# A change to a kernel

A Trainium2 kernel in raw Bass. Each change is traced through the code before it is run; then its result is given, and at the end why.

## The inputs

From the reference program:

~~~python
D_MODEL = 2048
BATCH = 1
SEQ = 256
DEPTH = 2
N_EVEN = (DEPTH + 1) // 2
N_ODD = DEPTH // 2
D_HY = D_MODEL // 2
D_SC = D_MODEL // 2
HY_STREAMS = 3
SC_STREAMS = 3
D_IN = HY_STREAMS * D_HY + SC_STREAMS * D_SC
SHORT_W = 3
FILTER_BANDS = 16
EMB_DIM = 1 + 2 * FILTER_BANDS
FILTER_HIDDEN = 64
DECAY_TARGET = 1e-2
FAST_DECAY_PCT = 0.3
SLOW_DECAY_PCT = 1.5
POOL_WINDOWS = (2, 4, 8, 16)
N_POOL_GROUPS = len(POOL_WINDOWS)
D_POOL_G = D_MODEL // N_POOL_GROUPS
D_FF = 4 * D_MODEL
NORM_EPS = 1e-6
DEPTH_2 = 1
MEM_LEN = 256
EPS = 1e-6
Q_BLOCK = 128
NEG_BIG = 1e9
MLA_HEADS = 8
MLA_NOPE = 128
MLA_ROPE = 64
MLA_V = 128
MLA_Q_RANK = 512
MLA_KV_RANK = 512
ROPE_THETA = 10000.0
NSA_HEADS = 4
NSA_DK = 192
NSA_DV = 128
CMP_LEN = 32
CMP_STRIDE = 16
SLC_LEN = 64
SLC_TOPN = 16
WIN = 512
MEM_HEADS = 4
MEM_DH = 128
MLA_WIDTH = MLA_HEADS * MLA_V
NSA_WIDTH = NSA_HEADS * NSA_DV
MEM_WIDTH = MEM_HEADS * MEM_DH
MIX_WIDTH = MLA_WIDTH + NSA_WIDTH + MEM_WIDTH
def setup_inputs(seed=0):
    out = dict(first_inputs(seed))
    for name, value in second_inputs(seed + 1).items():
        if name != "x":
            out[name + "_2"] = value
    return out
def setup_inputs(seed=0):
    import zlib
    import numpy as np
    out = dict(_drawn_inputs(seed))
    spreads = {}
    factors = {'mem_2': 4.235,
     'norm_g_2': 8.0,
     'q_norm_g_2': 8.0,
     'kv_norm_g_2': 26.039,
     'cmp_pe_k_2': 153.062,
     'cmp_pe_v_2': 200.0,
     'cmp_w1k_2': 8.0,
     'cmp_w2k_2': 8.0,
     'mem_norm_g_2': 8.0,
     'w_mem_kv_2': 4.011,
     'final_norm_g_2': 177.197}
    for name, (base, spread) in spreads.items():
        noise = np.random.default_rng([zlib.crc32(name.encode()), seed]).standard_normal(out[name].shape)
        drawn = base * np.exp(spread * noise) if base else spread * noise
        out[name] = __import__('jax').numpy.asarray(drawn.astype(out[name].dtype))
    for name, factor in factors.items():
        out[name] = (out[name] * factor).astype(out[name].dtype)
    return out
~~~

## The kernel

This version passes the check below. Parts that the changes do not touch are left out, as marked.

~~~python
import math
from contextlib import ExitStack
import numpy as np
import concourse.bass as bass
from concourse import mybir
T, D = 256, 2048
def shape_constants():
    f = np.arange(256)
    s = np.arange(256)
    th = np.pi * (2 * f[None, :] + 1) * s[:, None] / 512.0
    par = np.concatenate([s[0::2], s[1::2]])
    C, S = np.cos(th)[par, 0:128], -np.sin(th)[par, 0:128]
# ... lines 13 to 29 left out
    keep = u <= p + 128
# ... lines 31 to 38 left out
    def rows(a):
        a = np.asarray(a, np.float32)
        return np.ascontiguousarray(a.reshape(2, 128, -1).transpose(1, 0, 2).reshape(128, -1))
    return {
# ... lines 43 to 46 left out
        "c_pool": np.concatenate([rows(a) for a in pool], 1),
        "c_rope": np.concatenate([rows(np.cos(ra)), rows(np.sin(ra))], 1),
        "c_mask": np.ascontiguousarray(np.concatenate(masks, 1).astype(np.float32)),
        "c_cmp": rows(cb),
        "c_km": rows(kc),
# ... lines 52 to 71 left out
HEAD_ORDER = [8, 9, 10, 11, 0, 1, 2, 3, 12, 13, 14, 15, 4, 5, 6, 7]
Z_ORDER = [8, 9, 10, 11, 2, 3, 4, 5, 6, 7, 0, 1]
def laid_out(i):
# ... lines 75 to 104 left out
    o["w_o2"] = tile_w(np.concatenate([wo[128 * h:128 * h + 128] for h in HEAD_ORDER], 0), 512)
# ... lines 106 to 117 left out
    o["rows"] = np.stack([g[0, 1], g[0, 3], i["pool_scale"][0], g[1, 1], g[1, 3], i["final_norm_g_2"]], 0)
    o["w_f1"], o["w_f2"] = i["hy_filt_w1"][0], i["hy_filt_w2"][0]
    o["w_f3"] = np.concatenate([i["hy_filt_w3"][0], i["hy_filt_b3"]], 0)
    o["hy_bias"] = i["hy_bias"]
    return o
f32, f32r = mybir.dt.float32, mybir.dt.float32r
# ... lines 124 to 130 stand in the diff
FIRST = 3
BEHIND = 3
WHOLE = "w_ck", "w_cv"
NE = 6
TWO_PI_A, TWO_PI_B, MAGIC = 6.28125, 2 * math.pi - 6.28125, 12582912.0
def v3(ap, k):
    return ap.rearrange("p (k n) -> p k n", k=k)
class Memory:
    def __init__(self, nc, ctx):
# ... lines 140 to 151 left out
        self.R_g, self.R_gr = both("R_g", 4096)
        self.R_s, self.R_sr = both("R_s", 4096)
# ... lines 154 to 158 left out
        self.half = sb("half", 2)
        self.STAT = sb("STAT", 256)
        self.P = [ctx.enter_context(nc.psum_tensor(f"P{i}", [128, 512], f32)) for i in range(8)]
        R_h, R_f, R_fr, R_m, R_mr, R_g, R_s, cols, st = (
            self.R_h, self.R_f, self.R_fr, self.R_m, self.R_mr, self.R_g, self.R_s, self.cols, self.st)
        self.HH, self.HL = v3(R_h[:, 0:4096], 16), v3(R_h[:, 4096:8192], 16)
        self.GA = [lambda c, n=n: cols[:, 16 * n + c:16 * n + c + 1] for n in range(6)]
        self.M = v3(R_m[:, :], 2)
        self.SUMA = st[:, 8:16].rearrange("p (t g) -> p t g", t=2)
# ... lines 168 to 170 left out
        self.R1, self.R2, self.R3, self.R4 = st[:, 26:28], st[:, 28:30], st[:, 6:8], st[:, 30:32]
        self.XT = v3(R_g[:, :], 16)
        self.f_emb, self.f_w1, self.f_w2 = R_s[0:33, 2048:2304], R_s[0:33, 2304:2368], R_s[0:64, 2368:2432]
        self.f_a, self.f_b = v3(R_f[:, 0:2048], 2), v3(R_f[:, 2048:4096], 2)
        self.f_win, self.f_w3 = v3(R_f[:, 4096:6144], 2), R_f[0:65, 6144:8192]
        self.f_h1, self.f_h2 = R_s[0:64, 2432:2688], R_s[0:65, 2688:2944]
        self.f_t, self.f_u = R_s[0:64, 2944:3200], R_s[0:64, 3200:3456]
        self.brow = R_m[0:1, 0:1024]
        self.cB1, self.cB2, self.cFR = (cols[0:64, 224 + k:225 + k] for k in range(3))
        self.DFT = v3(R_s[:, 0:256], 2), v3(R_s[:, 256:512], 2)
        self.IC, self.IS = v3(R_s[:, 512:768], 2), v3(R_s[:, 768:1024], 2)
        self.Kr, self.Ki = v3(R_m[:, 0:2048], 2), v3(R_m[:, 2048:4096], 2)
        self.MH, self.ML = v3(R_fr[:, 0:4096], 16), v3(R_fr[:, 4096:8192], 16)
        self.G0, self.G1 = v3(R_g[:, 0:2048], 8), v3(R_g[:, 2048:4096], 8)
# ... lines 185 to 190 left out
        self.VT = [R_g[:, 512 * k:512 * k + 512] for k in range(4)]
# ... lines 192 to 196 left out
        self.chains = {0: self.chain, 1: self.chain,
                       2: [R_g[:, 2048:4096], R_f[:, 2048:4096], R_s[:, 0:2048], R_f[:, 4096:6144]]}
        self.first_raw = R_f[:, 0:2048]
        self.gain_row = R_f[:, 4096:6144]
        self.SH = [None, v3(R_sr[:, 0:1024], 8), v3(R_gr[:, 2048:3072], 8), self.HH[:, 0:8, 128:256], v3(R_gr[:, 0:1024], 8)]
        self.SL = [None, v3(R_sr[:, 1024:2048], 8), v3(R_gr[:, 3072:4096], 8), self.HL[:, 0:8, 128:256], v3(R_gr[:, 1024:2048], 8)]
        self.S_sum = [None] + [v3(R_m[:, 1024 * n:1024 * n + 1024], 8) for n in (0, 1, 3, 2)]
        self.mem_rows = R_s[:, 2048:4096]
        self.kT_mem, self.v_mem = v3(R_s[:, 2048:3072], 4), v3(R_s[:, 3072:4096], 2)
        self.mem_t = v3(R_s[:, :], 16)
        self.pool_c = v3(R_s[:, 0:2048], 8)
# ... lines 208 to 213 left out
        self.VM = v3(R_g[:, 0:2048], 2)
        self.QR = v3(R_g[:, 2048:3072], 4)
        self.KPE = R_g[:, 3072:3328]
        self.VS, self.VW = v3(R_g[:, 3328:3584], 2), v3(R_g[:, 3584:3840], 2)
        self.GATE = R_g[:, 3840:3864].rearrange("p (t g) -> p t g", t=2)
        self.CB = R_g[:, 3864:3984].rearrange("p (t h c) -> p t h c", t=2, h=4)
        self.CMK = R_g[:, 3984:4096]
        self.QNSA = v3(R_s[:, 0:1536], 6)
        self.KCA, self.KCB = R_s[:, 0:256], R_s[:, 256:512]
        self.kp_t = [R_s[:, 512 + 128 * t:640 + 128 * t] for t in range(2)]
        self.kc_t = [R_s[:, 768 + 128 * t:896 + 128 * t] for t in range(2)]
        self.qr_t = v3(R_g[:, 0:1024], 2)
# ... lines 226 to 241 left out
        self.CMAX, self.CSUM = cols[:, 232:240], cols[:, 240:248]
        self.QM = v3(R_f[:, 1024:2048], 4)
        self.MASK = v3(R_f[:, 2048:3328], 5)
        self.ACC = v3(R_f[:, 4096:5120], 2)
        self.OH0, self.OL0 = v3(R_fr[:, 6144:7168], 4), v3(R_fr[:, 7168:8192], 4)
# ... lines 247 to 253 stand in the diff
        return self.STAT[:, 8 * (n % 32):8 * (n % 32) + 8]
class Counts:
    def __init__(self, sems):
        self.sems, self.value, self.at = sems, {}, {}
    def restart(self):
# ... lines 259 to 269 left out
class Engine:
# ... lines 271 to 275 left out
    def wait_ge(self, *names):
        for name in names:
            if isinstance(name, list):
                self.wait_ge(*name)
            elif name is not None and self.live:
# ... lines 281 to 291 left out
    accumulate = blocks = centre = cmp_keys = cmp_out = cmp_ready = cmp_softmax = cmp_sum = cmp_take = cmp_turned = cmp_values = \
        cmp_values_out = cols_ready = compress = copy_out = copy_turned = double = filter_hidden = filter_out = \
        filter_sums = final_row = final_scale = finish = first_load = first_table = gate = \
        gated_silu = gated_v = gates = half_dft = half_silu = halved_rstd = halves = head_columns = inverse = key_tails = load_piece = load_tile = \
        masked_exp = memory_out = mla_out = nsa_out = ones_row = pair_scores = plain_exp = plain_parts = pool_scale = pool_windows = \
        product = norm_mean = norm_part = norm_whole = norm_root = relu_square = residual = rope = rope_keys = scale = scaled_parts = scores = side_load = side_taps = sine = sine_of = \
        split_high = split_low = square_sum = store = tile_sum = chain_load = chain_add = combine = operand_sum = times_row = times_row_apart = pads = group_sums = tail_keys = tail_rows = turn = v_times_k = values = warm = y_back = idle
class Pe(Engine):
# ... lines 300 to 303 left out
    def product(self, o, h, l, wh, wl, j, k, first, end, x_ready, free, *done):
        self.wait_ge(x_ready)
        self.wait_ge(("low", j, k))
        if first:
            self.wait_ge(free)
        self.mm(o, h, wh, first, False)
# ... lines 310 to 431 left out
class Act(Engine):
# ... lines 433 to 453 left out
    def square_sum(self, src, dst, o, ready, free, done, **scale):
        self.wait_ge(ready)
        self.wait_ge(free)
        self.e.activation(dst, src, ACT.Square, accum_out=o, **scale).then_inc(*self.inc("act_done", done))
# ... lines 458 to 466 left out
        for z, dst, w, bias, free in zip(zs, dsts, ws, biases, frees):
# ... lines 468 to 473 left out
    def copy_out(self, dst, src, ready, free, done, **scale):
        self.wait_ge(ready)
        self.wait_ge(free)
        self.copy(dst, src, done, **scale)
# ... lines 478 to 486 left out
        self.e.activation(o, src, ACT.Tanh, scale=0.5).then_inc(*self.inc("act_done", (done, "tanh")))
# ... lines 488 to 490 left out
        self.e.activation(o, src, ACT.Tanh, scale=rh).then_inc(*self.inc("act_done", (done, "tanh")))
# ... lines 492 to 508 left out
        self.copy(xs, xs, done, scale=r)
# ... lines 510 to 513 left out
class Dve(Engine):
# ... lines 515 to 519 left out
        op1, done = (op1_done[0], op1_done[1:]) if s1 is not None else (None, op1_done)
# ... lines 521 to 524 left out
    def split_low(self, k, d, hi, raw, low, ready, free, *lows):
        self.wait_ge(("high", k, d))
        self.e.tensor_tensor(low, raw, hi.bitcast(f32), ALU.subtract).then_inc(*self.inc("low_made", *lows))
# ... lines 528 to 531 left out
    def halves(self, done):
        self.e.memset(self.m.half[:, :], -0.5).then_inc(*self.inc("dve_done", done))
# ... lines 534 to 540 left out
    def norm_mean(self, s, y, hf, sums, dim, ready, half_ready, done):
        self.wait_ge(ready)
        if sums.shape[2] > 1:
            self.e.tensor_reduce(s, sums, AX.X, ALU.add).then_inc(*self.inc("dve_done"))
# ... lines 545 to 548 left out
    def norm_part(self, part, sums, dim, ready, done):
        self.wait_ge(ready)
        self.e.tensor_reduce(part, sums, AX.X, ALU.add).then_inc(*self.inc("dve_done"))
# ... lines 552 to 566 left out
    def times_row(self, dst, src, row, ready, done):
        self.wait_ge(ready)
        self.tt(dst, src, row, ALU.mult, done)
# ... lines 570 to 609 left out
    def side_taps(self, zs, dsts, ws, done):
        self.wait_ge((done, "centre"))
        for d, (z, dst, w) in enumerate(zip(zs, dsts, ws)):
            self.stt(dst[:, 1:256], z[:, 0:255], w[0], dst[:, 1:256], ALU.mult, ALU.add, (done, "left", d))
        for d, (z, dst, w) in enumerate(zip(zs, dsts, ws)):
            self.wait_ge((done, "left", d))
# ... lines 616 to 625 left out
    def v_times_k(self, fc, g, ks, ready, free, before, done):
# ... lines 627 to 638 left out
        else:
# ... lines 640 to 645 left out
            self.wait_ge(before)
# ... lines 647 to 662 left out
    def operand_sum(self, o, a, rest, ready, done):
        self.wait_ge(ready)
        for n, (q, op) in enumerate(rest):
            if n:
                self.wait_ge(self.own)
            self.tt(o, o if n else a, q, op, *([done] if n == len(rest) - 1 else []))
# ... lines 669 to 763 left out
    def nsa_out(self, acc, o, s, w, gate, first, ready, before, done):
# ... lines 765 to 767 left out
        self.wait_ge(before)
# ... lines 769 to 778 left out
        for rows in (slice(0, 64), slice(64, 128)):
# ... lines 780 to 820 left out
    def final_row(self, xs, r, row, ready, done):
        self.wait_ge(ready)
        self.stt(xs, xs, r, row, ALU.mult, ALU.mult, done)
class Pool(Engine):
# ... lines 825 to 838 left out
    def side_load(self, sem, o, i, free, done):
        self.wait_ge(free)
        self.e.dma_start(o, i).then_inc(*self.landed(sem, done))
# ... lines 842 to 864 left out
        self.first, self.second, self.parts = first, None, None
# ... lines 866 to 868 left out
def conduct(E, plan, listing):
    m, a, P, EV = E.m, E.a, E.m.P, E.m.EV
    serial = [0]
    def mark(what):
        serial[0] += 1
        return what, serial[0]
# ... lines 875 to 877 left out
    def load_ahead(n=None):
        while at_["load"] < min(len(plan), n or len(plan)) and not listing:
            k = at_["load"]
            name, i, parts, c, kind, more, l, o = plan[k]
# ... lines 882 to 888 left out
    def split_part(k, d, n, low_apart=False):
        name, _, parts, c, kind, more, l, o = plan[k]
# ... lines 891 to 898 left out
        free = None
# ... lines 900 to 954 left out
    def take(name, i=None, kind="load", more=None):
# ... lines 956 to 972 left out
        _, _, parts, c, _, _, l, o = plan[j]
# ... lines 974 to 976 left out
    def release(j, done, hold=False, between=None):
# ... lines 978 to 985 left out
    bank_free, bank_held = [[] for _ in range(8)], set()
# ... lines 987 to 991 left out
    def bank(hold=False):
# ... lines 993 to 1011 left out
    later, extra = [], []
    def nop():
# ... lines 1014 to 1023 left out
    def flush():
        while later:
            later.pop(0)()
    def flush_all():
        while later or extra:
            step()
    def gemm(name, xh, xl, x_names, nk, c, k0=0, steps=1, hold=False, lead=False, tail=False, late=False, behind=4, begun=None):
# ... lines 1031 to 1037 left out
        done, last_products = [None, None], []
        def product(q, j, wh, wl, k, t):
            kk = k0 + 4 * q + k
            while x_names[kk] is None or (isinstance(x_names[kk], list) and x_names[kk][t] is None):
# ... lines 1042 to 1076 left out
    def half_product(name, b, x, ready, tiles, end, onto, aside=nop):
        for n, tile in enumerate(tiles):
# ... lines 1079 to 1082 left out
            for k in range(4):
                kk = 4 * n + k
                while ready(kk) is None:
# ... lines 1086 to 1088 left out
                E.product(P[b][:, :], h, l, wh[:, k, :], wl[:, k, :], j, k, onto is None and n == k == 0, n == 1 and k == 3,
# ... lines 1090 to 1094 left out
    def plain_parts(h, l, p, ready):
        done = mark("parts")
        E.plain_parts(h, l, p, ready, done)
        return done
    def scaled_parts(h, l, p, gains, ready):
        done = mark("parts")
# ... lines 1101 to 1107 stand in the diff
            b, done = bank(), mark("turn")
            E.turn([P[b][:, 256 * d + 128 * t:256 * d + 128 * t + 128] for d in range(2) for t in range(2)],
                   [src(t, c + d) for d in range(2) for t in range(2)], src_names[c // 4], bank_free[b], done)
            place[c] = b, done
            return done
        def end(c, after=None):
            b, turned = place[c]
            p = v3(P[b][:, :], 2)
            ready = [turned, th_free, after]
            if gain is None:
                done = plain_parts(th[:, c:c + 2, :], tl[:, c:c + 2, :], p, ready)
# ... lines 1119 to 1124 stand in the diff
    def in_columns(src, ready, th, tl, gain, c, names):
        names[c], _ = scaled_parts(th[:, c:c + 1, :], tl[:, c:c + 1, :], src.unsqueeze(1), [gain(c)], ready)
    def all_of(parts):
        for turn, _ in parts:
            turn()
        for _, end in parts:
            end()
# ... lines 1132 to 1134 left out
    def rstd(sums, dim, o, ready, t=None, between=nop):
        s, y, u, hf = m.st[:, 0:2], m.st[:, 2:4], m.st[:, 4:6], m.half[:, :]
        if t is not None:
            sums = sums[:, t:t + 1, :]
            s, y, u, hf, o = (q[:, t:t + 1] for q in (s, y, u, hf, o))
        done = mark("rstd")
        E.norm_mean(s, y, hf, sums, dim, ready, half_m, done)
# ... lines 1142 to 1144 left out
    def square_sum(src, o, ready, **scale):
        k, done = ev(), mark("squares")
        E.square_sum(src, EV[k][:, 0:src.shape[1]], o, ready, ev_free[k], done, **scale)
        ev_free[k] = [done]
        return done
    def evac(banks, ready, c=512, scale=m.R1, scale_m=None):
        ks, ms = [], []
        for t in range(2):
            k, done = ev(hold=True), mark("evacuated")
            E.copy_out(EV[k][:, 0:c], P[banks[t]][:, 0:c], [ready, scale_m], ev_free[k], done, scale=scale[:, t:t + 1])
# ... lines 1155 to 1159 left out
        b, done = bank(), mark("turn")
# ... lines 1161 to 1167 left out
    def side_load(sem, o, i, *free):
        done = mark("side load")
        E.side_load(sem, o, i, list(free), done)
        return done
    def load_row(n, slot, *free):
        return side_load(f"row{slot}", m.R_g[:, 2048 * slot:2048 * slot + 2048], a["rows"][n].partition_broadcast(128), *free)
    def x_columns(res, th, tl, gain, filler=None):
        start, get, out_of, squares_of, gained, apart, last_products = res
        x_names, r = [[None, None] for _ in range(4)], []
        names, parts = columns(lambda t, c: m.X[:, t, 128 * c:128 * c + 128], x_names, 16, th, tl, gain)
        sums = []
# ... lines 1179 to 1181 left out
        def squares(gs, end=False):
            for g in gs:
                sums.extend(square_sum(m.piece(t, g), m.SUMB[:, t, g:g + 1], list(x_names[g])) for t in range(2))
            if end:
                r.append(rstd(m.SUMB, D, m.R1, sums))
        def pieces(g):
            both_of(parts[2 * g])
            both_of(parts[2 * g + 1])
        def early(t):
# ... lines 1191 to 1196 left out
            ts = slice(128 * t, 128 * t + 128)
            def end(c, b, turned):
                q = slice(c, c + 2)
                done, each = scaled_parts(th[:, q, ts], tl[:, q, ts], v3(P[b][:, 0:256], 2), [gain(c), gain(c + 1)], turned)
# ... lines 1201 to 1204 left out
            def half(g):
# ... lines 1206 to 1208 left out
        if filler is None:
# ... lines 1210 to 1215 left out
            first, second = early(0)
# ... lines 1217 to 1291 left out
    XT, HH, HL, MH, ML, M, GA = m.XT, m.HH, m.HL, m.MH, m.ML, m.M, m.GA
# ... lines 1293 to 1297 left out
    bank_free[b] = ev_free[k] = [warmed]
# ... lines 1299 to 1359 left out
        done = mark("sine")
        E.sine(P[b][0:64, 0:256], cb, o, ready, done)
        bank_free[b] = [(done, "taken")]
        fl["angle"] = (done, "angle")
    def sine_of(o):
        done = mark("sine")
# ... lines 1366 to 1368 left out
        b, done = bank(), mark("hidden")
# ... lines 1370 to 1374 left out
        b, done, ones = bank(), mark("hidden"), mark("ones")
# ... lines 1376 to 1382 left out
        b, done = bank(), mark("filter")
# ... lines 1384 to 1386 left out
        bank_free[b] = [fl[t, g]]
    def filter_4():
        done = mark("kernels")
        E.filter_sums([fl[0, 2], fl[0, 3]], [fl[t, g] for t in range(2) for g in range(4)], fl["b"], done)
        fl["m"] = [(done, "difference"), (done, "sum")]
    k_names = []
    def half_dft(which, src, d0, d1, ready, dst_free=None):
        be, bo = bank(), bank()
        k, done = ev(), mark("dft")
        E.half_dft(which, src, be, bo, k, d0, d1, ready, [bank_free[be], bank_free[bo]], ev_free[k], dst_free, done)
        bank_free[bo] = [(done, "odd")]
        ev_free[k] = [done]
        bank_free[be] = [done]
        return done
    def k_parts(which, q):
        src = (m.f_win, m.f_b)[which]
# ... lines 1403 to 1406 left out
        g, dst = slice(512 * g, 512 * g + 512), (m.Kr, m.Ki)[which]
        src = m.k_h[which][:, :, g], m.k_l[which][:, :, g]
# ... lines 1409 to 1420 left out
        done = mark("conv")
# ... lines 1422 to 1424 left out
    def gate(o, z, g, ready, free=None):
        done = mark("gated")
        E.gate(o, z, g, ready, free, done)
        return done
    def mixer_columns(kind, c, b, turned):
        z = v3(P[b][:, :], 2)
        if kind in ("x1", "v", "x0"):
# ... lines 1432 to 1435 left out
            if kind == "v":
                k, done = ev(), mark("vx")
                ds = [EV[k][:, 256 * d:256 * d + 256] for d in range(2)]
                ends = conv(zs, ds, ws, bs, turned, [ev_free[k]] * 2)
# ... lines 1440 to 1442 left out
            else:
                G, gm = (G0, g0_m) if kind == "x1" else (G1, g1_m)
                ends = conv(zs, [G[:, c + d, :] for d in range(2)], ws, bs, turned, [gm[c], gm[c + 1]])
# ... lines 1446 to 1452 left out
        elif kind == "xv":
            done = gate(G0[:, c:c + 2, :], z, G0[:, c:c + 2, :], [turned, g0_m[c]])
            bank_free[b] = [done]
            ends = conv([G0[:, c + d, :] for d in range(2)], [G1[:, c + d, :] for d in range(2)],
# ... lines 1457 to 1469 left out
        b, done = bank(), mark("turn")
# ... lines 1471 to 1475 left out
        bank_free[b] = [copied]
# ... lines 1477 to 1483 left out
        ks, done = [ev() for _ in range(4)], mark("vk")
# ... lines 1485 to 1490 left out
        b, done = bank(), mark("y")
# ... lines 1492 to 1495 left out
        done = gate(e3, v3(P[b][:, :], 2), G1[:, c:c + 2, :], [done, g1_m[c], g1_m[c + 1]], ev_free[k])
        bank_free[b] = [done]
# ... lines 1498 to 1500 left out
    def mixer_turns(kind, c, ks, ms):
        turned = [(c + d, *staged_turn(ks, ms, c + d)) for d in (0, 2)]
        for pair_of, b, done in turned:
# ... lines 1504 to 1506 left out
        banks, done = gemm("w_z", HH, HL, h_m, 16, 512, steps=2)
# ... lines 1508 to 1523 left out
    sums, gm = [], []
# ... lines 1525 to 1544 left out
    HLEFT, HRIGHT = slice(0, 8), slice(8, 16)
    TOP, BOTTOM = slice(0, 128), slice(128, 256)
    def mlp(l, x_get, row, at=None, filler=None, late=False):
# ... lines 1548 to 1551 left out
        acc_m, s_m = {}, {}
        sums, gm, row_m = [], [], []
        for j in range(2):
            E.chain_load(j, m.chain[j], a[up_w][8 + j], x_done, ("chained", l, 1, 0, j))
        def keep_x():
            kept = side_load("kept", a["x_kept"], m.X.rearrange("p t n -> p (t n)"), list(x_m))
# ... lines 1558 to 1567 left out
        def turned(c, ks, ms):
            return staged_turn(ks, ms, c)
        def taken(c, b, done, free=None):
# ... lines 1571 to 1579 left out
        def combine(k, x, y, op, ready, free=None):
# ... lines 1581 to 1602 left out
        def sum_of(n):
            left, right = (lambda X: X[:, HLEFT, :].bitcast(f32)), (lambda X: X[:, HRIGHT, :].bitcast(f32))
            s_m[n] = mark("operand sum")
            add, sub = ALU.add, ALU.subtract
            h = {"11": left(HH)[:, :, TOP], "21": left(HH)[:, :, BOTTOM], "12": right(HH)[:, :, TOP], "22": right(HH)[:, :, BOTTOM]}
            r = {"11": left(HL)[:, :, TOP], "21": left(HL)[:, :, BOTTOM], "12": right(HL)[:, :, TOP], "22": right(HL)[:, :, BOTTOM]}
            first, rest = {
# ... lines 1610 to 1643 left out
        def both_ways(e, up_banks, down_banks):
# ... lines 1645 to 1652 left out
            def first(b, done):
                copied(1, b, done)
            def second(b, done):
# ... lines 1656 to 1711 left out
            right = [(c, *turned(c, right_ks(), right_ms())) for c in (4, 6)]
            def left_turns():
                left = [(c, *turned(c, left_ks(), left_ms())) for c in (0, 2)]
# ... lines 1715 to 1773 left out
    x_m, sums, pm = [], [], {}
# ... lines 1775 to 1789 left out
    banks, done = gemm("w_mkv", HH, HL, memory["x"], 16, 512, steps=2, hold=True)
    scale_m = load_row(2, 0, x_m[3])
    row_m = load_row(3, 1, x_m[3])
    def turn_plain(ks, ms, c0, n, dst, width=128, dst_free=None, more=(), last=True):
# ... lines 1794 to 1812 left out
        bank_free[b] = [d_m[c]]
# ... lines 1814 to 1816 left out
    sums, gm, sc_done = [], [], []
    def pool_gain(t, g=3):
        dst, done = M[:, t, 512 * g:512 * g + 512], mark("gained")
# ... lines 1820 to 1822 left out
        banks, done = gemm("w_p", MH, ML, d_m, 4, 512, k0=4 * g)
# ... lines 1824 to 1836 left out
    def memory_values():
        first = at_["take"]
        banks, done = gemm("w_mkv", HH, HL, memory["x"], 16, 512, steps=2, hold=True)
# ... lines 1840 to 1851 left out
    def ranked(name, th, tl, gain):
        banks, done = gemm(name, HH, HL, h_m, 16, 512, steps=2, hold=True)
# ... lines 1854 to 1860 left out
        names, parts = columns(lambda t, c: EV[ks[t]][:, 128 * c:128 * c + 128], [ns], 4, th, tl, gain)
        def run(i):
            turned = both_of(parts[i])
# ... lines 1864 to 1870 left out
        k1, k2, done = ev(), ev(), mark("rope")
# ... lines 1872 to 1875 left out
    banks, done = gemm("w_i2", HH, HL, h_m, 16, 396, steps=2, hold=True, lead=True)
# ... lines 1877 to 1881 left out
        bank_free[banks[t]] = [kt[t]]
# ... lines 1883 to 1897 left out
        b, done, copied = bank(), mark("turn"), mark("copied")
        E.turn([P[b][:, 128 * t:128 * t + 128] for t in range(2)], [m.kp_t[t] for t in range(2)], kp, bank_free[b], done)
        E.rope_keys(b, done, list(gain_free), copied)
        bank_free[b] = [copied]
        kpe_m.extend([copied, done])
    def kc_turn():
        b, done, copied = bank(), mark("turn"), mark("copied")
# ... lines 1905 to 1907 left out
        bank_free[b] = [copied]
        kc_m.extend([(copied, "first"), copied])
    def vc_turn():
        b, done, copied = bank(), mark("turn"), mark("copied")
        E.turn([P[b][:, 128 * t:128 * t + 128] for t in range(2)], [EV[ks[t]][:, 256:384] for t in range(2)], ms, bank_free[b], done)
        E.copy_turned(m.VC, P[b][:, 0:256], done, None, copied)
        bank_free[b] = [copied]
# ... lines 1915 to 1938 left out
    def compress_k(q):
# ... lines 1940 to 1943 left out
        rows = [8 * q + r for r in range(8)]
# ... lines 1945 to 1947 left out
    def compress_v(q):
        b = cmp_m["b"]
        j, w = take("w_cv")
        rows = [16 * q + r for r in range(16)]
# ... lines 1952 to 1963 left out
        bank_free[b] = [copied]
# ... lines 1965 to 1978 left out
        bank_free[b] = [cmp_m["silu"]]
        bank_held.discard(b)
    def cmp_turn():
        b, done = bank(), mark("turn")
# ... lines 1983 to 1986 left out
        bank_free[b] = [cmp_m["ht"]]
    def cmp_out():
        b, b2, done, out = bank(), bank(), mark("compressed"), mark("compressed")
        E.cmp_out(b, b2, [cmp_m["ht"], c2_m], [bank_free[b], bank_free[b2]], done, out)
        cmp_m["kv"] = [(out, "k"), (out, "v")]
        bank_free[b], bank_free[b2] = [(out, "k")], [(out, "v")]
# ... lines 1993 to 2019 left out
    banks, done = gemm("w_uq", m.CQH, m.CQL, cq_m, 4, 512, steps=2)
    qr_w = [rope(t, 8, P[banks[t]][:, :], m.qr_t[:, t, :], done, list(gain_free)) for t in range(2)]
    for t in range(2):
        bank_free[banks[t]] = [qr_w[t]]
# ... lines 2024 to 2032 left out
        bank_free[b] = [copied]
# ... lines 2034 to 2043 left out
    banks, done = gemm("w_i3", HH, HL, h_m, 16, 512, steps=2)
# ... lines 2045 to 2050 left out
        b, done, ks, kw = bank(), mark("turn"), mark("copied"), mark("copied")
# ... lines 2052 to 2055 left out
        bank_free[b] = [kw]
# ... lines 2057 to 2059 left out
        b, done, copied = bank(), mark("turn"), mark("copied")
        E.turn([P[b][:, 128 * t:128 * t + 128] for t in range(2)], [EV[ks3[t]][:, 384:512] for t in range(2)], ms3, bank_free[b], done)
        E.key_tails(b, done, copied)
        bank_free[b] = [copied]
# ... lines 2064 to 2068 left out
    ZO = M
    z_m, o_m, nsa_m = {}, {}, {}
    def z_group(name, n, onto=False, between=None):
        banks, done = gemm(name, HH, HL, h_m, 16, 512, steps=2, hold="all")
# ... lines 2073 to 2094 left out
        E.pair_scores(banks, whole, halves, spans, ready, [bank_free[b] for b in banks], scored)
        return [(b, scored) for b in banks]
    def attend(b, scored, v, v_names_, scale, mask, after, head=None):
        slot[0] += 1
        S = m.stat(slot[0])
        kx, done = ev(hold=True), mark("exp")
# ... lines 2101 to 2116 left out
        def turn():
            r, turned, copied = mark("inverse"), mark("turn"), mark("copied")
# ... lines 2119 to 2133 left out
    def plain(head):
        def after(t, o, S, done, r):
# ... lines 2136 to 2139 left out
    def gated(head):
        def after(t, o, S, done, r):
# ... lines 2142 to 2145 left out
    def nsa_acc(h, which, first, last):
        def after(t, o, S, done, r):
# ... lines 2148 to 2167 left out
    acc_free = []
# ... lines 2169 to 2195 left out
    def cmp_turned():
        b, turned = bank(), mark("turn")
        cmp_m["pt"] = mark("copied")
        E.turn([P[b][:, 128 * t:128 * t + 128] for t in range(2)],
               [m.CP[:, t].rearrange("p h c -> p (h c)") for t in range(2)], cmp_m["p"], bank_free[b], turned)
        E.copy_out(m.CPT, P[b][:, 0:256], turned, None, cmp_m["pt"])
        bank_free[b] = [cmp_m["pt"]]
    def cmp_values(t):
        b, done, out = bank(), mark("values"), mark("nsa")
        E.cmp_values(b, m.CPT[:, 128 * t:128 * t + 128], [cmp_m["pt"], cmp_m["ready"]], bank_free[b], done)
        E.cmp_values_out(b, t, [done, ga, [nsa_m[h, t] for h in range(4)]], out)
        for h in range(4):
            nsa_m[h, t] = (out, h)
        bank_free[b] = [(out, 3)]
    def mla_heads():
        def over():
            head_step()
            acc_free.extend(o_m[h, t] for h in (6, 7) for t in range(2))
            cmp_m["ready"], cmp_m["keys"] = mark("diagonal"), mark("keys")
            E.cmp_keys([cmp_m["kv"], ranks_done], cmp_m["keys"])
            E.cmp_ready([cmp_m["kv"], list(acc_free)], cmp_m["ready"])
# ... lines 2217 to 2219 left out
    banks, done = gemm("w_i4", HH, HL, h_m, 16, 512, steps=2, hold="all")
    flush()
# ... lines 2222 to 2225 left out
    later.append(nop)
    compress_done = [list(kpe_m), list(kc_m), list(blk_m.values())]
    later.append(lambda: qnsa_m.extend(turn_plain(ks4, ms4, 128, 3, m.QNSA[:, 0:3, :], 128, compress_done, more=vw_m)))
    banks, done = gemm("w_i5", HH, HL, h_m, 16, 384, steps=2, hold="all")
    flush()
    ks5, ms5 = evac(banks, done, 384, scale_m=list(r1_m))
    later.append(nop)
    later.append(lambda: qnsa_m.extend(turn_plain(ks5, ms5, 0, 3, m.QNSA[:, 3:6, :], 128, compress_done)))
    extra += [lambda h=h: head_step(nsa(h, 1)) for h in range(4)] + [cmp_softmax, head_step, head_step, cmp_turned, lambda: cmp_values(0), lambda: cmp_values(1)]
    banks, done = gemm("w_i6", HH, HL, h_m, 16, 512, steps=2, hold="all")
    flush()
    ks6, ms6 = evac(banks, done, scale_m=list(r1_m))
    later.append(nop)
    later.append(lambda: qm_m.extend(turn_plain(ks6, ms6, 0, 4, m.QM, 128)))
    z_group("w_i9", 2)
    extra += [lambda h=h: head_step(nsa(h, 2)) for h in range(4)] + [head_step, head_step]
    later += [nop, nop]
    z_group("w_i10", 3)
    extra += [lambda h=h: head_step(mem_head(h)) for h in range(4)] + [head_step, head_step]
    later += [nop, nop]
    z_group("w_i7", 0, True)
    nsa_used = [o_m[8 + h, t] for h in range(4) for t in range(2)]
    for j in range(2):
        E.chain_load(j, m.chains[2][j], a["w_o2"][j], nsa_used, ("chained", 2, 0, 0, j))
        E.chain_load(j + 2, m.chains[2][j + 2], a["w_o2"][4 + j], nsa_used, ("linked", 2, 0, j))
    for j in range(2):
        E.chain_add(j + 2, m.chains[2][j + 2], a["w_o2"][6 + j], ("linked", 2, 0, j), ("chained", 2, 0, 4, j))
    class Heads:
        def __init__(self, k0):
# ... lines 2255 to 2262 stand in the diff
    o_cols = Row(o0_m)
    def mem_columns(done):
        flush_all()
# ... lines 2266 to 2304 stand in the diff
        xo_m[t, g] = done
        return done
    def from_x(t, g, src, ready):
        done = mark("x")
        E.combine(m.piece(t, g), m.piece(t, g), src, ALU.subtract, [ready, xo_m[t, g]], None, done)
        xo_m[t, g] = done
        return done
    def copied(n, b, done):
        k, name = ev(hold=True), mark("product copied")
        E.copy_out(EV[k][:, :], P[b][:, :], done, ev_free[k], name)
        ks[n], ms[n] = k, name
    def first(b, done):
        copied(1, b, done)
    def second(b, done):
        bank_free[b] = [onto_x(0, 0, P[b][:, :], done)]
        output_of(0, 0)
    def fifth(b, done):
        copied(5, b, done)
        z_used[1] = done
        let_go(ks[5], onto_x(1, 1, EV[ks[5]][:, :], ms[5]))
    def third(b, done):
        bank_free[b] = [onto_x(0, 1, P[b][:, :], done)]
    def added(b, done):
        name = mark("combined")
        E.combine(EV[ks[1]][:, :], P[b][:, :], EV[ks[1]][:, :], ALU.add, [done, ms[1]], None, name)
        bank_free[b] = [name]
        ms[1] = name
    def sixth(b, done):
# ... lines 2333 to 2338 stand in the diff
        output_of(1, 1)
    def fourth(b, done):
        bank_free[b] = [onto_x(1, 0, P[b][:, :], done)]
        let_go(ks[1], onto_x(1, 0, EV[ks[1]][:, :], ms[1]))
        output_of(1, 0)
    def plain_tile(g, q, banks):
        j, wh, wl = take("w_o2", 4 * g + q)
        wh, wl = v3(wh, 4), v3(wl, 4)
        for k in range(4):
            kk = 4 * q + k
            while o_cols[kk] is None:
                step()
            for t in range(2):
                whose = ([("product", j, t)] if k == 3 else []) + ([("used", j, k // 2)] if t == 1 and k % 2 else [])
                E.product(P[banks[t]][:, :], oh[kk][:, 128 * t:128 * t + 128], ol[kk][:, 128 * t:128 * t + 128], wh[:, k, :], wl[:, k, :],
                          j, k, q == k == 0, q == 3 and k == 3, o_cols[kk], bank_free[banks[t]], *whose)
        done = ("product", j, 1)
        release(j, done, between=(lambda: group_out(g, banks, [done] * 2)) if q == 3 else None)
# ... lines 2357 to 2361 left out
    def half(n, b, tiles, end, onto=None):
        if n in (1, 2, 4):
            k0, rows = (0 if n == 1 else 8), (BOTTOM if n == 4 else TOP)
            x, ready = lambda k: (oh[k0 + k][:, rows], ol[k0 + k][:, rows]), lambda k: o_cols[k0 + k]
        else:
            z = {5: 1, 3: 4, 6: 2, 7: 3}[n]
            while ("parts", z) not in s_m:
                step()
            x, ready = lambda k: (m.ZH[z][:, k, :], m.ZL[z][:, k, :]), lambda k: s_m["parts", z]
        half_product("w_o2", way[b], x, ready, tiles, end, onto)
    linked = lambda s: [(CHAIN[s] + j if s < 4 else 4 + j, "chain", (2, 0, s, j)) for j in range(2)]
    plain_of = lambda i: [(i + j,) for j in range(2)]
    straight = pair()
    way = pair()
    plain_tile(2, 0, straight)
    half(1, 0, linked(0), first)
    plain_tile(2, 1, straight)
# ... lines 2379 to 2385 stand in the diff
    half(6, 0, linked(2), sixth)
# ... lines 2387 to 2392 stand in the diff
    _, done = gemm("w_o2", oh, ol, o_cols, 16, 512, steps=1, tail=True, begun=(straight, 2, 12))
    for t in range(2):
        xs, c, r = m.piece(t, 3), slice(t, t + 1), mark("rstd")
        onto_x(t, 3, P[straight[t]][:, :], done[t])
        output_of(t, 3)
# ... lines 2398 to 2404 stand in the diff
        for q in (2, 0):
            done_ = mark("stored")
            E.store(t, q, [ends[q], ends[q + 1]], done_)
    E.finish(done_)
    assert listing or at_["take"] == len(plan)
SEMAPHORES = (["product_done", "turn_done", "high_made", "act_done", "low_made", "dve_done", "pow_done", "row0", "row1", "stored"]
              + [f"ring{k}" for k in range(NL + 1)] + [f"link{k}" for k in range(4)] + ["added0", "added1", "added2", "added3", "gain", "kept", "back0", "back1"] + [f"w{k}" for k in range(4)] + [f"xt{c}" for c in (0, 2, 4, 6, 8, 12)] + [f"x{g}" for g in range(4)] + [f"c{k}" for k in range(17)])
# ... lines 2412 to 2447 left out
def kernel(**inputs):
# ... lines 2449 to 2456 left out
    aps["x_kept"] = nc.dram_tensor("x_kept", (128, 4096), mybir.dt.float32).ap()
# ... lines 2458 to 2461 left out
~~~

## The check

Each version is built for the chip and then run in the instruction-level simulator with its race detector on. The run must end, and the outputs must be finite and agree with the reference within bounds. A version can fail by a data race, a semaphore race, a deadlock, NaN or inf, wrong values, a read of memory that it has not written, or a refusal by the build. The simulator fills memory that was never written with NaN and refuses most reads of bytes that still belong to an earlier tile. The race detector takes semaphore waits and drains, with what follows from them, as order. Queue order serves between TensorE's matmuls and transposes, except in the row-tile case below; on another engine it does not order a compute instruction's write after an earlier compute instruction's read, whatever the distance. It also counts as data races, when nothing orders them, two engines on one PSUM bank and 32-partition quadrant, reads included; two matmuls from different row tiles of one tiling mode into one bank and quadrant; and two Pool instructions in which different Q7 cores both read or both write the same 16 partitions, the cores being counted from each operand's start partition. A wait on an engine's compute instruction covers its earlier compute instructions. Most reads of SBUF or PSUM bytes last written under another tensor's name are refused, padding included.

## Change 1, to the kernel above

~~~diff
--- before.py
+++ after.py
@@ -124,7 +124,7 @@
 ALU, ACT, AX = mybir.AluOpType, mybir.ActivationFunctionType, mybir.AxisListType
 NL = 3
 NO = 3
-Z_BEFORE = {1: ((), ()), 2: ((1,), ()), 4: ((2,), (1,)), 3: ((4,), (2,))}
+Z_AFTER = {1: (), 3: (1,), 2: (1, 3), 4: (2,)}
 AHEAD = 2
 CHAIN = (0, 4, 6, 2)
 CHAINED = "w_u0", "w_u1", "w_o2"
@@ -247,7 +247,10 @@
         R_mr = self.R_mr
         self.ZH = [None, v3(R_mr[:, 0:1024], 8), v3(R_mr[:, 2048:3072], 8), v3(R_mr[:, 0:1024], 8), v3(R_fr[:, 0:1024], 8)]
         self.ZL = [None, v3(R_mr[:, 1024:2048], 8), v3(R_mr[:, 3072:4096], 8), v3(R_mr[:, 1024:2048], 8), v3(R_fr[:, 1024:2048], 8)]
-        self.Z_sum = [None] + [v3(R_s[:, n:n + 1024], 8) for n in (2048, 3072, 3072, 2048)]
+        self.zc = {"11": v3(R_g[:, 0:1024], 8), "21": v3(R_g[:, 1024:2048], 8), "12": v3(R_s[:, 2048:3072], 8), "22": v3(R_s[:, 3072:4096], 8)}
+        self.Z_sum = [None, self.zc["22"], self.zc["11"], self.zc["21"], self.zc["12"]]
+        self.z_left, self.z_right = (r.rearrange("p (h c n) -> p c h n", h=2, c=8) for r in (R_g[:, 0:2048], R_s[:, 2048:4096]))
+        self.final_gain = R_s[:, 2048:4096]
     def piece(self, t, g):
         return self.X[:, t, 512 * g:512 * g + 512]
     def stat(self, n):
@@ -1101,7 +1104,7 @@
         each = [(done, "low", d) for d in range(len(gains))]
         E.scaled_parts(h, l, p, gains, ready, done, each)
         return done, each
-    def columns(src, src_names, n, th, tl, gain=None, th_free=None):
+    def columns(src, src_names, n, th, tl, gain=None, th_free=None, keep=None):
         names = [None] * n
         place = {}
         def turn(c):
@@ -1119,6 +1122,10 @@
             else:
                 done, _ = scaled_parts(th[:, c:c + 2, :], tl[:, c:c + 2, :], p, [gain(c), gain(c + 1)], ready)
             bank_free[b] = [done]
+            if keep is not None:
+                dst, free, kept = keep(c)
+                E.copy_out(dst, p.rearrange("p c (h n) -> p c h n", h=2), turned, free, kept)
+                bank_free[b].append(kept)
             names[c] = names[c + 1] = done
             return turned
         return names, [(lambda c=c: turn(c), lambda after=None, c=c: end(c, after)) for c in range(0, n, 2)]
@@ -2255,8 +2262,16 @@
             self.k0 = k0
         def __getitem__(self, g):
             return [o_m[HEAD_ORDER[self.k0 + 4 * g + h], t] for h in range(4) for t in range(2)]
+    zc_m = [None] * 16
     def heads_of(k0, n, th, tl, after=None):
-        return columns(lambda t, c: ZO[:, t, 128 * HEAD_ORDER[k0 + c]:128 * HEAD_ORDER[k0 + c] + 128], Heads(k0), n, th, tl, th_free=after)
+        def keep(c):
+            k = k0 + c
+            zc_m[k] = zc_m[k + 1] = mark("column kept")
+            if k < 8:
+                return m.z_left[:, k:k + 2], list(acc_free), zc_m[k]
+            return m.z_right[:, k - 8:k - 6], [o_m[12 + h, t] for h in range(4) for t in range(2)], zc_m[k]
+        return columns(lambda t, c: ZO[:, t, 128 * HEAD_ORDER[k0 + c]:128 * HEAD_ORDER[k0 + c] + 128], Heads(k0), n, th, tl,
+                       th_free=after, keep=keep)
     o0_m, parts = heads_of(0, 4, m.OH0, m.OL0)
     extra += [lambda: all_of(parts), nop]
     later += [nop, nop]
@@ -2266,39 +2281,30 @@
         o_cols.second, o_cols.parts = heads_of(4, 12, HH, HL, done)
         all_of(o_cols.parts[0:2])
     z_group("w_i8", 1, True, mem_columns)
-    gf_m = side_load("row0", m.R_g[:, 0:2048], a["rows"][5].partition_broadcast(128), acc_free)
-    later += [lambda: all_of(o_cols.parts[2:4]), lambda: z_sum(1, (0,)), lambda: all_of(o_cols.parts[4:6]), lambda: z_sum(1, (1,)),
-              lambda: z_parts(1), lambda: z_sum(2), lambda: z_parts(2), lambda: z_sum(4), lambda: z_parts(4)]
+    later += [lambda: all_of(o_cols.parts[2:4]), nop, lambda: all_of(o_cols.parts[4:6]), lambda: z_sum(1),
+              lambda: (z_parts(1), z_sum(3)), lambda: (z_sum(2), z_sum(4)), lambda: z_parts(4), lambda: final_gain(), lambda: z_parts(2)]
     oh = [m.OH0[:, k, :] for k in range(4)] + [HH[:, k, :] for k in range(12)]
     ol = [m.OL0[:, k, :] for k in range(4)] + [HL[:, k, :] for k in range(12)]
     sums, ym, part_m, xo_m, s_m = {}, {}, {}, {(t, g): x_m[g] for t in range(2) for g in range(4)}, {}
     ks, ms, z_used = {}, {}, {}
-    def z_sum(n, halves=(0, 1)):
-        z, add, sub = m.Z_sum, ALU.add, ALU.subtract
-        left, right = [(m.OH0, m.OL0), (HH[:, 0:4], HL[:, 0:4])], [(HH[:, 4:8], HL[:, 4:8]), (HH[:, 8:12], HL[:, 8:12])]
-        before = [z_made[p] for p in Z_BEFORE[n][0]] + [s_m["parts", p] for p in Z_BEFORE[n][1]]
-        z_made.setdefault(n, [])
-        for half in halves:
-            q, done = slice(4 * half, 4 * half + 4), mark("operand sum")
-            l, r = ([p.bitcast(f32) for p in side[half]] for side in (left, right))
-            first, rest = {
-                1: (l[0][:, :, BOTTOM], [(l[1][:, :, BOTTOM], add), (r[0][:, :, BOTTOM], sub), (r[1][:, :, BOTTOM], sub)]),
-                2: (z[1][:, q], [(l[0][:, :, TOP], sub), (l[1][:, :, TOP], sub)]),
-                3: (l[0][:, :, TOP], [(l[1][:, :, TOP], add), (l[0][:, :, BOTTOM], sub), (l[1][:, :, BOTTOM], sub)]),
-                4: (z[2][:, q], [(r[0][:, :, TOP], add), (r[1][:, :, TOP], add)]),
-            }[n]
-            E.operand_sum(z[n][:, q], first, rest, [[o_cols[4 * half + k] for k in (0, 1, 2, 3, 8, 9, 10, 11)], before, heads_used], done)
-            z_made[n].append(done)
-    z_made = {}
-    heads_used = [o_m[12 + h, t] for h in range(4) for t in range(2)]
+    def z_sum(n):
+        z, c = m.Z_sum, m.zc
+        first, second, op = {1: (c["21"], c["22"], ALU.subtract), 3: (c["11"], c["21"], ALU.subtract),
+                             2: (z[1], c["11"], ALU.subtract), 4: (z[2], c["12"], ALU.add)}[n]
+        z_made[n] = mark("operand sum")
+        E.operand_sum(z[n], first, [(second, op)], [list(zc_m), [z_made[p] for p in Z_AFTER[n]]], z_made[n])
+    def final_gain():
+        gf_m.append(side_load("row0", m.final_gain, a["rows"][5].partition_broadcast(128), s_m["parts", 1], s_m["parts", 4]))
+    z_made, gf_m, row_parts = {}, [], []
     def z_parts(n, *free):
         s_m["parts", n] = plain_parts(m.ZH[n], m.ZL[n], m.Z_sum[n], [z_made[n], list(o_cols[k] for k in range(16)), list(free)])
     def output_of(t, g):
-        xs = m.piece(t, g)
-        sums[g, t] = square_sum(xs, m.SUMA[:, t, g:g + 1], xo_m[t, g])
+        sums[g, t] = square_sum(m.piece(t, g), m.SUMA[:, t, g:g + 1], xo_m[t, g])
+        def rows():
+            ym[t, g] = mark("y")
+            E.times_row(m.piece(t, g), m.piece(t, g), m.final_gain[:, 512 * g:512 * g + 512], [sums[g, t], gf_m], ym[t, g])
         if g < 3:
-            ym[t, g] = mark("y")
-            E.times_row(xs, xs, m.R_g[:, 512 * g:512 * g + 512], [sums[g, t], gf_m], ym[t, g])
+            row_parts.append(rows)
     def onto_x(t, g, src, ready):
         done = mark("x")
         E.accumulate(m.piece(t, g), src, [ready, xo_m[t, g]], done)
@@ -2333,6 +2339,8 @@
         added(b, done)
         ms[1] = [ms[1], from_x(0, 1, EV[ks[1]][:, :], ms[1])]
         output_of(0, 1)
+        later.extend(row_parts)
+        row_parts.clear()
     def seventh(b, done):
         added(b, done)
         ms[1] = [ms[1], from_x(1, 1, EV[ks[1]][:, :], ms[1])]
@@ -2379,7 +2387,7 @@
     half(2, 0, plain_of(2), second, ms[1])
     plain_tile(2, 2, straight)
     half(5, 1, linked(1), fifth)
-    later.extend([lambda: z_sum(3), lambda: z_parts(3, z_used[1])])
+    later.append(lambda: z_parts(3, z_used[1]))
     plain_tile(2, 3, straight)
     half(3, 1, plain_of(6), third, ms[5])
     plain_tile(3, 0, straight)
@@ -2387,6 +2395,8 @@
     plain_tile(3, 1, straight)
     half(7, 0, linked(4), seventh)
     half(4, 1, linked(3), fourth)
+    later.extend(row_parts)
+    flush()
     for t in range(2):
         part_m[t] = mark("part")
         E.norm_part(m.R4[:, t:t + 1], m.SUMA[:, t, 0:3], D, [sums[g, t] for g in range(3)], part_m[t])
@@ -2398,7 +2408,7 @@
         E.norm_whole(m.st[:, c], m.st[:, 2 + t:3 + t], m.half[:, c], m.SUMA[:, t, 3:4], m.R4[:, c], D, [sums[3, t], part_m[t]], half_m, r)
         E.norm_root(m.st[:, c], m.st[:, 2 + t:3 + t], m.st[:, 4 + t:5 + t], m.R2[:, c], r)
         ends = [mark("y") for _ in range(4)]
-        E.final_row(xs, m.R2[:, t:t + 1], m.R_g[:, 1536:2048], [r, gf_m], ends[3])
+        E.final_row(xs, m.R2[:, t:t + 1], m.final_gain[:, 1536:2048], [r, gf_m], ends[3])
         for q in (2, 1):
             E.final_scale(m.piece(t, q), m.R2[:, t:t + 1], [r, ym[t, q]], ends[q])
         E.scale(m.piece(t, 0), m.piece(t, 0), m.R2[:, t:t + 1], [r, ym[t, 0]], ends[0])
~~~

### Trace

1. The diff in order.
- `Z_BEFORE` becomes `Z_AFTER = {1: (), 3: (1,), 2: (1, 3), 4: (2,)}`.
- `Memory` gains `zc` ("11" R_g 0:1024, "21" R_g 1024:2048, "12" R_s 2048:3072, "22" R_s 3072:4096), a new `Z_sum`, the views `z_left`/`z_right`, and `final_gain` = R_s 2048:4096.
- `columns` gains `keep`: one extra `E.copy_out` out of PSUM bank b per column pair, plus a second entry in `bank_free[b]`.
- `heads_of` supplies `keep`, with names in `zc_m`.
- The gain row load moves from R_g after `z_group("w_i8")` into `later`, still on semaphore `row0`.
- `z_sum` works from the copies. `z_sum(3)` moves earlier.
- `times_row` is deferred through `row_parts`. It and `final_row` read `final_gain`.

2. Algebra of the sums. The old forms were 1 = left bottom − right bottom, 2 = sum1 − left top, 3 = left top − left bottom, 4 = sum2 + right top. The new ones are 1 = 21−22, 3 = 11−21, 2 = z1−11, 4 = z2+12. With 21 as left bottom, 22 as right bottom, 11 as left top and 12 as right top, all four agree.

3. Does `keep` place columns there? `z_left` is "p (h c n) -> p c h n" with h=2, c=8, n=128. For k=0, h=0 lands at 0:128 and h=1 at 1024:1152, so top goes to "11" and bottom to "21". For k=6 the pair is c=6,7, whose last bottom element ends at 2048. For k=8 the index is `k - 8:k - 6` = 0:2 in `z_right`. For k=14 it is 6:8. The source `p.rearrange("p c (h n) -> p c h n", h=2)` has shape [128,2,2,128], and so has the destination. The shapes and the layout hold.

4. In-place hazards. z[1] is "22", z[3] is "21", z[2] is "11", z[4] is "12". Sum 3 overwrites "21", which sum 1 reads; `Z_AFTER[3] = (1,)` orders it. Sum 2 overwrites "11", read by sum 3; `Z_AFTER[2] = (1, 3)` orders it. Sum 4 reads z[2] and waits on 2. Sum 2 only reads z[1], so `z_parts(1)` beside it is harmless. All are elementwise on the same addresses.

5. Do the gain load's waits cover "12" and "22"? Their readers are parts 1 and 4, sum 1, sum 2 (z[1]) and sum 4. `final_gain` waits `s_m["parts", 1], s_m["parts", 4]`. Parts 4 waits `z_made[4]`, which followed sum 2. `z_parts(2)` and `z_parts(3)` read R_g, which is not overwritten. In `later`, `z_parts(4)` precedes `final_gain()`, so the keys exist. Covered.

6. Are the copy destinations free? `keep` for k<8 waits `list(acc_free)`, the wait under which the old gain load filled R_g 0:2048. `cmp_ready` already uses `acc_free` after `over` fills it, and the NSA head work follows that. For k≥8 the wait is on `o_m[12 + h, t]`, the former `heads_used`, which guarded R_s 2048:4096 for the old sums. `chains[2]` takes R_g 2048:4096 and R_s 0:2048 only. The first step in which k≥8 is copied is `all_of(o_cols.parts[2:4])`, run after the memory heads. No conflict shows in SBUF.

7. Now the PSUM side of the added copy. In `end(c)`:
`done = plain_parts(th[:, c:c + 2, :], tl[:, c:c + 2, :], p, ready)`
then `E.copy_out(dst, p.rearrange(...), turned, free, kept)`.
`heads_of` passes no gain, so the plain branch runs. Printed `copy_out` is in `class Act`: `self.wait_ge(ready)`, `self.wait_ge(free)`, `self.copy(dst, src, done, **scale)`. So ScalarE reads bank b, all 128 partitions, after only `turned` and the `acc_free` or memory-head names. `done` of the parts is not among its waits.

8. Who else reads bank b then? The body of `plain_parts` is left out, but it receives one source `p` in PSUM and makes h and l, where the low part is the source minus the rounded high part, as `split_low` does with `tensor_tensor(low, raw, hi.bitcast(f32), ALU.subtract)` on `Dve`. A two-tensor subtraction is not something ACTIVATE offers: it computes func(scale·in+bias) with immediates or [P,1] operands. The Trainium skill's PSUM page shuts GpSimd out of PSUM, and TensorE cannot read it. So VectorE reads p in bank b for the low part.

9. Is that VectorE read ordered with the copy? Take c=0 of the first `heads_of(0, 4, ...)`, bank b. If the high part is on ScalarE, its queue holds high, then the copy. VectorE waits for high, then subtracts. The wait on high covers ScalarE instructions up to high, not the copy behind it. The copy does not wait for VectorE. If both parts are on VectorE, the copy and those reads depend only on `turned`. In neither arrangement does either side wait for the other.

10. Could the free waits order them by accident? For c=0, `acc_free` names MLA heads 6 and 7, long finished. For k=8, the memory-head outputs are themselves needed before the turn. Neither follows the low part of this pair. `bank_free[b].append(kept)` protects only the next owner of the bank. Therefore nothing orders the two reads. The PSUM page states that two engines on one bank and quadrant collide, ScalarE read against VectorE read included, and the check counts it as a data race.

11. The remaining places. `row_parts` from groups (0,0), (1,1) and others are moved into `later` in `sixth`, after `final_gain()` in that list; the rest are added before `flush()`, so `ym[t, q]` exists for q 0 to 2. `gf_m` is a list filled before any row runs. `times_row` waits for `sums[g, t]`, so X is squared first. `z_parts(3, z_used[1])` keeps its wait for the reuse of ZH[1]. Nothing there is met earlier.

12. Weighing. The sums, copies and gain row appear sound in values and in SBUF order. The one fault found is the ScalarE copy of bank b unordered with VectorE's low-part read of that bank, repeated for all eight column pairs and present in every arrangement the printed lines allow. The unseen body of `plain_parts` is the only reserve. The forecast is a data race through a PSUM bank conflict.

Verdict before the run: it fails with a data race (chance of passing: 14 in 100).

### Result

The version failed with a data race.

~~~text
PsumBankConflict: PSUM bank conflict (core 0): DVE READ(P4) and the earlier Activation READ(P4) both use PSUM bank 4, partitions 0-31, and nothing orders them: the earlier instruction is Activation instruction #1593 and engine DVE is only synchronized with Activation instructions through #1592.
Prior Instruction I-4336 : ACT Activation out=[dt.float32@R_g_set:[[4096, 128], [128, 2], [1024, 2], [1, 128]]] in=[dt.float32@P4_set:[[512, 128], [1, 512]], 0, 1, 0] func=ActivationFunctionType.Copy  update:S[s_act_done]++1
Current Instruction I-8305 : DVE TensorTensor wait:S[s_act_done]>=627 out=[dt.float32r@R_f_r_set+7168:[[8192, 128], [1, 512]]] in=[dt.float32@P4_set:[[512, 128], [1, 512]], dt.float32@R_f_r_set+6144:[[8192, 128], [1, 512]]] op=AluOpType.subtract  update:S[s_dve_done]++1
~~~

## Trying a fix

Steps 7 to 10 found this fault. Activation #1593 is the copy of P4 to the start of `R_g`; DVE I-8305, reading P4 and `OH0` at +6144 to write `OL0` at +7168, waits only through #1592. The copy has to wait for the pair's `done`.

~~~diff
--- before.py
+++ after.py
@@ -1125,5 +1125,5 @@
             if keep is not None:
                 dst, free, kept = keep(c)
-                E.copy_out(dst, p.rearrange("p c (h n) -> p c h n", h=2), turned, free, kept)
+                E.copy_out(dst, p.rearrange("p c (h n) -> p c h n", h=2), done, free, kept)
                 bank_free[b].append(kept)
             names[c] = names[c + 1] = done
~~~

`done` already frees the bank and tells the products that both parts exist, so it very likely names the VectorE subtraction. The copy then follows that read for all eight pairs. A cycle is unlikely: the subtraction needs only work issued before the copy, and `bank_free[b]` still holds `kept`. The main reserve is a second fault behind the first, in the reuse of `R_g` and `R_s` or in the deferred gain rows. Chance of passing: 83 in 100.

The patched version passed the check.

The pass bears out that waiting for `done` orders the copy after the subtract, for all eight pairs; that `done` names that subtract was inferred, since the body of `plain_parts` is left out. The patch cures the fault and keeps the whole change. The patched version was not run on a chip.

## Why change 1 failed

The deciding rule stands in the check and in the Trainium skill's PSUM page: accesses by two engines to one bank and quadrant must be ordered, reads against reads included. Before the change `end` had no reader of the bank beyond the parts, and `bank_free[b] = [done]` held the next owner back. The page measured wrong data and status 1004, so on a chip the reads can return wrong data when they overlap.

The trace in hindsight. The forecast was right. Steps 7 to 10 decided it. Step 8 rested on the left-out body of `plain_parts`; the message's subtract settles it, and it settles step 9's two arrangements in favour of the one where VectorE waits on ScalarE.

Step 6's "only" is false as written: `chains[2]` also takes R_f 2048:4096 and R_f 4096:6144, though in R_g and R_s it takes just the ranges named. Step 11 is false in naming (1,1) among the rows that `sixth` moves: the printed `output_of(1, 1)` stands in `seventh`, which runs after `sixth`, so that row is added by the `later.extend(row_parts)` before `flush()`. Step 9's "depend only on `turned`" leaves out `th_free` and `after` in the parts' `ready` and the copy's `free` names; none of them follows the other engine's read. None of these slips touches the fault.

To carry over. When one engine's access to a PSUM bank is added beside another engine's access to the same bank and 32-partition quadrant, reads included, check that waits order one of the two after the other. Freeing the bank after both orders only the next owner, and a copy placed behind the ScalarE instruction that VectorE waits for is not covered by that wait.
